# A change to a kernel

A Trainium2 kernel in raw Bass. Each change is traced through the code before it is run; then its result is given, and at the end why.

## The inputs

From the reference program:

~~~python
D_MODEL = 1024
BATCH = 1
SEQ = 512
DEPTH = 2
HEAD_DIM = 64
ATTN_HQ = 8
ATTN_HKV = 2
ATTN_GROUP = ATTN_HQ // ATTN_HKV
WINDOW = 128
ATTN_BLOCK = 128
ROT_DIM = HEAD_DIM // 4
ROPE_THETA = 500000.0
DN_H = 4
DN_DK = 64
DN_DV = 64
DN_CONV = 4
DN_CHUNK = 64
CV_GROUPS = 4
CV_C = CV_GROUPS * HEAD_DIM
CV_K = 31
ATTN_QW = ATTN_HQ * HEAD_DIM
ATTN_KVW = ATTN_HKV * HEAD_DIM
DN_KW = DN_H * DN_DK
DN_VW = DN_H * DN_DV
D_MIX = ATTN_QW + DN_VW + CV_C
IN_SIZES = (ATTN_QW, ATTN_KVW, ATTN_KVW, DN_KW, DN_KW, DN_VW, DN_H, DN_H, DN_VW, 2 * CV_C)
N_IN = ATTN_QW + 2 * ATTN_KVW + 2 * DN_KW + 2 * DN_VW + 2 * DN_H + 2 * CV_C
D_FF = 2816
N_EXPERTS = 8
TOP_K = 2
D_FF_EXPERT = 1024
N_DENSE = (DEPTH + 1) // 2
N_MOE = DEPTH // 2
EPS = 1e-6
kernel_name = 'hymba_style_swa_deltanet_conformer_moe_adaln'
~~~

The reference program's inputs, by name, type and shape:

~~~text
x: float32 [1, 512, 1024]
c: float32 [1, 1024]
positions: int32 [1, 512]
ada_w: float32 [2, 2, 1024, 3072]
ada_b: float32 [2, 2, 3072]
norm_mix_g: float32 [2, 1024]
norm_ffn_g: float32 [2, 1024]
w_in: float32 [2, 1024, 2312]
attn_sinks: float32 [2, 8]
dn_conv_w: float32 [2, 4, 768]
dn_a_log: float32 [2, 4]
dn_dt_bias: float32 [2, 4]
dn_norm_g: float32 [2, 64]
cv_dw_w: float32 [2, 31, 256]
cv_dw_b: float32 [2, 256]
cv_ln_g: float32 [2, 256]
cv_ln_b: float32 [2, 256]
w_out: float32 [2, 1024, 1024]
ffn_w_gate: float32 [1, 1024, 2816]
ffn_w_up: float32 [1, 1024, 2816]
ffn_w_down: float32 [1, 2816, 1024]
router_w: float32 [1, 1024, 8]
router_b: float32 [1, 8]
moe_w_gate: float32 [1, 8, 1024, 1024]
moe_w_up: float32 [1, 8, 1024, 1024]
moe_w_down: float32 [1, 8, 1024, 1024]
final_norm_g: float32 [1024]
~~~

## The kernel

This version passes the check below. Parts that the changes do not touch are left out, as marked.

~~~python
import numpy as np
import concourse.bass as bass
from concourse import mybir
from contextlib import ExitStack
F32 = mybir.dt.float32
F32R = mybir.dt.float32r
I32 = mybir.dt.int32
ALU = mybir.AluOpType
ACT = mybir.ActivationFunctionType
AX = mybir.AxisListType
P = 128
D = 1024
S = 512
# ... lines 14 to 21 left out
CV_K = 31
# ... lines 23 to 42 left out
for _n, _w in (("adab", 96), ("ng", 4 * DC), ("fg", DC), ("c", DC), ("wba", DEPTH * DC * 8), ("dtb", DEPTH),
               ("alog", DEPTH), ("sink", DEPTH * 8), ("dconv", DEPTH * 6 * 4), ("dng", DEPTH),
               ("cconv", DEPTH * 2 * CV_K), ("cb", DEPTH * 2), ("lng", DEPTH * 2), ("lnb", DEPTH * 2),
# ... lines 46 to 68 left out
G_IN, G_GATE, G_FFN, G_END = 8, 12, 20, 48
# ... lines 70 to 72 left out
LANDED_BEFORE = 2 * [2 + (G_FFN - G_IN) // 2] + 2 * [2] + 2 * [G_END - G_FFN] + (RING - 6) * [0]
def slot_of(head):
    return head % 2 * 2 + head // 2
def constants():
# ... lines 77 to 113 left out
    for hp in range(2):
        for par in range(2):
            h = hp * 2 + par
            selg[4 + h, hp, par * 64:par * 64 + 64] = 1.0
            heads[par * 64:par * 64 + 64, hp, 4 + h] = 1.0
            heads[par * 64:par * 64 + 64, 2 + hp, h] = 1.0
# ... lines 120 to 145 left out
def trunk(nc, xT, consts, params, pos, ada, w8, w11, wm, outT):
    ctx = ExitStack()
    with ctx:
        def sb(name, shape, dt=F32, stack=ctx):
            return stack.enter_context(nc.sbuf_tensor(name, [P] + shape, dt))
        sems = {}
        def sem(name):
            if name not in sems:
                sems[name] = ctx.enter_context(nc.semaphore(name))
            return sems[name]
# ... lines 156 to 167 left out
        cosb = sb("cosb", [S])
        sinb = sb("sinb", [S])
# ... lines 170 to 176 left out
        with ExitStack() as room:
            sb("below", [6 * KD * P + 13 * 1024], stack=room)
            posi = sb("posi", [S], I32, stack=room)
            ang = sb("ang", [5, S], stack=room)
# ... lines 181 to 226 left out
        def adar(g):
            at = 5 + 2 * (g % 4) if g < G_IN else 13 + 2 * (g % 2)
            return scr[:, at * 1024:(at + 2) * 1024]
        def ada_landed(engine, g):
            if g < G_IN:
                engine.wait_ge(sem(f"landed{g % 4}"), 16 * (g // 4) + 16)
            else:
                engine.wait_ge(sem(f"landed{g % 2}"), 16 * (2 + (g - G_IN) // 2) + 16)
# ... lines 235 to 238 left out
        ps = ctx.enter_context(nc.psum_tensor("ps", [P, 8, 512], F32))
# ... lines 240 to 253 left out
        def four_banks():
            return ps[:, 2:6, :].rearrange("p b (v j) -> p (b v) j", j=128)
        def byhead(ap):
            return ap.rearrange("p (h m j) -> p h m j", h=4, m=4)
        def side(ap, n):
            return ap[:, n * S:(n + 1) * S]
# ... lines 260 to 262 left out
        TT, TC, EL, EA, XX, MT, QG, NP = (unit(n) for n in (3, 4, 5, 6, 6, 11, 12, 2))
        KGAT, VBKBG, UW = pairs(unit(7, 2)), pairs(unit(9, 2)), pairs(unit(0, 2))
        ST = unit(11)[:, 0:7 * 128].rearrange("p (n a j) -> p n a j", n=7, a=2)
        EX = [side(unit(3 + a // 2), a % 2).rearrange("p (c k) -> p c k", c=2) for a in range(4)]
        PT = [side(unit(9 + a // 2), a % 2).rearrange("p (c k q) -> p c k q", c=2, k=2) for a in range(4)]
        OSQ, ORMS, YD = unit(5), unit(6), unit(12)
        ZERO = unit(18)
        QT = [side(unit(19 + c // 2), c % 2) for c in range(4)]
        KT, VT = side(unit(21), 0), side(unit(21), 1)
        ON = side(unit(21), 1)
        UT, CY, ZT = unit(22), unit(23), unit(24)
        ROTT = side(unit(25), 0)
        VTOK = side(unit(25), 1).rearrange("p (n d) -> p n d", n=4)
        R8, LN8, G8, Z8, T8, X8 = (side(unit(n), a)[0:8] for n, a in ((24, 0), (24, 1), (25, 0), (25, 1), (23, 0), (22, 0)))
# ... lines 277 to 285 left out
        def tile_of(kind):
            if kind < K0:
                return QT[kind]
            return {K0: KT, V0: VT, CB: side(CY, 0), CB + 1: side(CY, 1), DZ: side(ZT, 0), DZ + 1: side(ZT, 1)}[kind]
        def conv_in(i):
            return VV[:, i - 4, :] if i >= 4 else QK[:, i // 2, i % 2, :]
        def by_pe(g):
            return g < G_IN and g % 2 == 1
        def summed(g):
            return g // 2 + 1 if g < G_IN else g + 1 - G_IN // 2
        LO_OF = [[6 * layer + at for at in (1, 3, 5, 6)] for layer in range(DEPTH)]
        block = ctx.enter_context(nc.Block())
        @block.sync
        def _(sp):
            def load_ada(g):
                if g == G_IN:
                    sp.wait_ge(sem("sincos"), 2)
                before = g - 4 if g < G_IN else g - 2
                if 0 <= before < G_IN and g < G_IN:
                    if by_pe(before):
                        sp.wait_ge(sem("ada_used"), before + 1)
                    else:
                        sp.wait_ge(sem("ada_acc"), summed(before))
                elif before >= G_IN:
                    sp.wait_ge(sem("ada_acc"), summed(before))
                ring = g % 4 if g < G_IN else g % 2
                sp.dma_start(adar(g), ada[g, :, :]).then_inc(sem(f"landed{ring}"), 16)
            def load_ada_half(g, half):
                if g == G_FFN:
                    sp.wait_ge(sem("ylo_ready"), 6)
                elif half == 0:
                    sp.wait_ge(sem("ada_hstep"), 7 * (g - 1 - G_FFN) + 4)
                else:
                    sp.wait_ge(sem("ada_acc"), summed(g - 1))
                sp.dma_start(adah[:, half, :], ada[g, :, half * 1024:half * 1024 + 1024])\
                    .then_inc(sem(f"landed{4 + half}"), 16)
            def load_tile(g):
                if g >= 2:
                    sp.wait_ge(sem("lo_ready"), g - 1)
                wide = T_DN0 <= g < T_DN0 + 16
                at = g if g < T_DN0 else g - 16
                for first in (T_IN[0], T_IN[1] - 16):
                    if first <= at < first + N_IN_TILES:
                        at = first + ORDER[at - first]
                        break
                src = w11[g - T_DN0, :, :] if wide else w8[at, :, :]
                width = KD * P if wide else DC * P
                sp.dma_start(raw[:, g % 2, 0:width], src).then_inc(sem(f"tile_in{g % 2}"), 16)
            sp.dma_start(par[:], params).then_inc(sem("par_in"), 16)
            sp.dma_start(posi[:], pos.partition_broadcast(P)).then_inc(sem("pos_in"), 16)
            load_ada(0)
            load_ada(1)
            sp.dma_start(cst[:], consts).then_inc(sem("cst_in"), 16)
            load_ada(2)
            load_ada(3)
            sp.dma_start(x[:], xT.rearrange("(c p) s -> p c s", p=P)).then_inc(sem("x_in"), 16)
            load_tile(0)
            load_tile(1)
            for g in range(4, G_IN):
                load_ada(g)
            for t in range(N_IN_TILES):
                load_tile(t + 2)
                if t == 0:
# ... lines 349 to 359 stand in the diff
            for i in range(FC):
                for j in range(2):
                    load_tile(T_GU0 + 2 * i + j + 2)
                    load_ada_half(G_FFN + i, j)
            for n in range(DC):
                for j in range(2):
                    load_tile(T_DN0 + 2 * n + j + 2)
                    if G_FFN + FC + n < G_END:
                        load_ada_half(G_FFN + FC + n, j)
            for g in range(T_IN[1] + 2, T_MOE + 2):
                load_tile(g)
            def load_moe(g, at):
                if g >= RING:
                    low_done(sp, g - RING)
                sp.dma_start(rawm_tile(g), wm[bass.ds(at, 1), :, g % 2 * 2 * S:(g % 2 + 1) * 2 * S]
                             .rearrange("a p n -> p (a n)")).then_inc(sem(f"landed{g % RING}"), 16)
            def load_slots(b):
                if b >= 2:
                    sp.wait_ge(sem("xt_done"), b - 1)
                sp.dma_start(xg[:, b % 2, :], xs[b * P:(b + 1) * P, :]).then_inc(sem(f"xg_in{b % 2}"), 16)
            def store_slots(b):
                sp.wait_ge(sem("y_ready"), b + 1)
                sp.dma_start(ys[b * P:(b + 1) * P, :], yb[:, b % 2, :]).then_inc(sem(f"y_out{b % 2}"), 16)
            sp.wait_ge(sem("ylo_ready"), 6 * DEPTH)
            for b in range(NB):
                if b < NE:
                    expert = b
                else:
                    if b == NE:
                        sp.wait_ge(sem("eb_ready"), 1)
                    expert = sp.value_load(ebi[0:1, b - NE:b - NE + 1], min_val=0, max_val=NE - 1)
                for t in range(NT):
                    if b == 0 and t == RING:
                        sp.wait_ge(sem("xs_done"), 8 * 16)
                        load_slots(0)
                        load_slots(1)
                    if b and t == 16 and b + 1 < NB:
                        load_slots(b + 1)
                    if b and t == 20:
                        store_slots(b - 1)
                    at = expert * NUN + t // 2
                    if not isinstance(at, int):
                        at = sp.snap(at, min_val=0, max_val=NE * NUN - 1)
                    load_moe(b * NT + t, at)
            store_slots(NB - 1)
            for c in range(4):
                sp.wait_ge(sem("out_ready"), c + 1)
                sp.dma_start(outT.rearrange("(n p) s -> p n s", p=P)[:, :, c * P:(c + 1) * P], x[:, :, c * P:(c + 1) * P])\
                    .then_inc(sem("stored"), 16)
            sp.wait_ge(sem("stored"), 4 * 16)
        @block.gpsimd
        def _(pool):
            for name in ("bank_free0", "bank_free1", "glo_ready"):
                pool.sem_inc(sem(name), 1)
            pool.memset(ZERO, 0.0).then_inc(sem("zeroed"), 1)
            two_pi = 2 * np.pi
            c1 = 6.28125
            c2 = float(np.float32(np.round((two_pi - c1) * 2 ** 17) / 2 ** 17))
# ... lines 418 to 426 left out
            turn(pool.tensor_copy(ang[:, 0, :], posi[:]))
            pool.wait_ge(sem("cst_in"), 16)
            turn(pool.tensor_scalar(ang[:, 0, :], ang[:, 0, :], C("invf"), None, ALU.mult))
            for n, shift in ((2, 0.0), (3, 0.25)):
                turn(pool.tensor_scalar(ang[:, 1, :], ang[:, 0, :], float(1 / two_pi), shift, ALU.mult, ALU.add))
                turn(pool.tensor_scalar(ang[:, 1, :], ang[:, 1, :], magic, None, ALU.add))
                turn(pool.tensor_scalar(ang[:, 1, :], ang[:, 1, :], magic, None, ALU.subtract))
                prev = ang[:, 0, :]
                for cc in (c1, c2, c3, c4):
                    turn(pool.tensor_scalar(ang[:, 4, :], ang[:, 1, :], -cc, None, ALU.mult))
                    turn(pool.tensor_tensor(ang[:, n, :], ang[:, 4, :], prev, ALU.add))
                    prev = ang[:, n, :]
                turn(pool.tensor_scalar(ang[:, n, :], ang[:, n, :], float(two_pi * shift), float(np.float32(3.1415925)),
                                        ALU.add, ALU.min))
                pool.tensor_scalar(ang[:, n, :], ang[:, n, :], -float(np.float32(3.1415925)), None, ALU.max)\
                    .then_inc(sem("ang_ready"), 1)
# ... lines 443 to 458 left out
        def _(pe):
# ... lines 460 to 496 left out
            for layer in range(DEPTH):
# ... lines 498 to 529 left out
                def columns():
# ... lines 531 to 536 left out
                    for hp in range(2):
                        ins = pe.matmul(ps[:, 7, 192 + 8 * hp:200 + 8 * hp], C("selg", 8)[:, hp * P:(hp + 1) * P],
# ... lines 539 to 552 left out
                def query_scale(hp):
                    pe.wait_ge(sem("ex8_ready"), v)
                    if hp:
                        pe.wait_ge(sem("qg_ready"), 2 * layer + 1)
                    pe.matmul(ps[:, 6, :], C("selg", 8)[:, hp * P:(hp + 1) * P], X8, start=True, stop=True)\
# ... lines 558 to 563 left out
                def feature_units():
                    for hp in range(2):
                        for m in range(4):
                            for cp in range(2):
                                for par in range(2):
                                    yield 2 * hp + par, 2 * m + cp, (2 * par + hp) * 4 + m, slice(64 * cp, 64 * cp + 64), \
# ... lines 570 to 609 left out
                def solve():
# ... lines 611 to 615 left out
                    ins.then_inc(sem("uw_done"), 1)
                def absorb():
                    pe.wait_ge(sem("uw_low"), v)
                    pe.wait_ge(sem("uw_high"), v)
                    for hd, m, cp, u, cr, pr in units():
                        at = hd // 2 * 8 + 4 * cp + m
                        ins = pe.matmul(ps[64 * (hd % 2):64 * (hd % 2) + 64, 2 + at // 4, at % 4 * 128:at % 4 * 128 + 128],
                                        UW[cr, u, 64:128], KGAT[cr, u, :], start=True, stop=True)
                    ins.then_inc(sem("wk_done"), 1)
                def scan_step(n):
                    cr = slice(64 * (n % 2), 64 * (n % 2) + 64)
                    if n == 0:
                        pe.wait_ge(sem("np_ready"), v)
                        pe.wait_ge(sem("r_ready"), v)
                    else:
                        pe.wait_ge(sem("state_ready"), 7 * layer + n)
                    for k in range(2 if n else 1):
                        if k:
                            pe.wait_ge(sem("scan_begun"), 6 * layer + n)
                        for hp in range(2):
                            for par in range(2):
                                u = (2 * par + hp) * 4 + n // 2
                                pr = slice(64 * par, 64 * par + 64)
                                o = ps[pr, 5 + 2 * hp, 256 + n % 2 * 64:320 + n % 2 * 64]
                                if k == 0:
                                    ins = pe.matmul(o, KGAT[cr, u, 0:64], UW[cr, u, 0:64], start=True, stop=(n == 0))
                                else:
                                    ins = pe.matmul(o, cmp(NP)[pr, hp * 8 + n % 2 * 4 + n // 2, :], ST[pr, n - 1, hp, :],
                                                    start=False, stop=True)
                        ins.then_inc(sem("scan_begun" if n and k == 0 else "scan_done"), 1)
                def outputs():
                    pe.wait_ge(sem("state_ready"), 7 * v)
                    def of_state(hp, par, n):
                        pr = slice(64 * par, 64 * par + 64)
                        return pe.matmul(ps[pr, 6 + hp, n * 64:n * 64 + 64], ST[pr, n - 1, hp, :], cmp(QG)[pr, hp * 8 + n, :],
                                         start=True, stop=False)
                    def of_chunk(hp, par, n):
                        u, pr = (2 * par + hp) * 4 + n // 2, slice(64 * par, 64 * par + 64)
                        cr = slice(64 * (n % 2), 64 * (n % 2) + 64)
                        return pe.matmul(ps[pr, 6 + hp, n * 64:n * 64 + 64], UW[cr, u, 0:64], KGAT[cr, u, 64:128],
                                         start=(n == 0), stop=True)
                    for m in range(NCH // 2):
                        for hp in range(2):
                            for n, par in ((2 * m, 1), (2 * m + 1, 0)):
                                if n:
                                    ins = of_state(hp, par, n)
                            ins.then_inc(sem("o_states"), 1)
                            if m or hp:
                                pe.wait_ge(sem("o_chunks"), 8 * layer + 2 * m + hp)
                            for n, par in ((2 * m, 0), (2 * m + 1, 1)):
                                if n:
                                    of_state(1 - hp, par, n)
                                of_chunk(1 - hp, par, n)
                            pe.wait_ge(sem("o_states"), 8 * layer + 2 * m + hp + 1)
                            of_chunk(hp, 1, 2 * m)
                            of_chunk(hp, 0, 2 * m + 1).then_inc(sem("o_chunks"), 1)
                def output_sums():
                    pe.wait_ge(sem("o_read"), v)
                    for hp in range(2):
                        ins = pe.matmul(ps[:, 6 + hp, :], C("bones"), side(OSQ, hp), start=True, stop=True)
# ... lines 676 to 761 left out
                def conv_sum(src, waited, done):
                    pe.wait_ge(sem(waited), v)
                    for n in range(2):
                        ins = pe.matmul(ps[:, 6, :], C("ones"), side(src, n), start=(n == 0), stop=(n == 1))
# ... lines 766 to 788 left out
                if layer == 0:
                    pe.wait_ge(sem("crms_ready"), 1)
                    for g in range(G_IN, G_GATE):
# ... lines 792 to 925 left out
        def _(act):
# ... lines 927 to 964 left out
            for layer in range(DEPTH):
# ... lines 966 to 985 left out
                    act.wait_ge(sem("cols_done"), v)
                    cols = ps[:, 7, 128:192].rearrange("p (m k h) -> p m k h", m=4, k=4)
                    mark(act.activation(colb, cols[:, :, 3, :], ACT.Copy), "act_step")
                    act.activation(cole, cols[:, :, 0:3, :], ACT.Exp)
                    act.activation(egl, ps[:, 7, 192:208], ACT.Exp).then_inc(sem("cole_ready"), 1)
                def decays(kind, out):
                    act.wait_ge(sem("spread_done"), 2 * layer + kind + 1)
                    for u in range(NU):
                        ins = act.activation(cmp(out)[:, u, :], two(2 + 2 * kind)[:, u, :], ACT.Exp,
                                             bias=colb[:, u % 4, u // 4:u // 4 + 1])
                    ins.then_inc(sem("et_ready"), 1)
                def queries_by_keys():
                    act.wait_ge(sem("gram_read"), 2 * layer + 1)
                    act.activation(KGAT[:, :, 64:128], four_banks()[:, :, 64:128], ACT.Copy).then_inc(sem("gram_read"), 1)
                def values_scaled(par):
                    act.wait_ge(sem("vtok_done"), 2 * layer + par + 1)
                    for u in range(8 * par, 8 * par + 8):
                        ins = act.activation(VBKBG[:, u, 0:64], ps[:, 6, u % 8 * 64:u % 8 * 64 + 64], ACT.Copy,
                                             scale=cole[:, u % 4, 2, u // 4:u // 4 + 1])
                    ins.then_inc(sem("vb_ready"), 1)
                def x_out(lv):
                    act.wait_ge(sem("x_done"), 5 * layer + lv)
                    if lv == 1:
                        act.wait_ge(sem("at_ready"), v)
                    else:
                        act.wait_ge(sem("yt_done"), 5 * layer + lv - 1)
                    act.activation(cmp(XX), two(2), ACT.Copy).then_inc(sem("xs_ready"), 1)
                def solved():
                    act.wait_ge(sem("uw_done"), v)
                    act.activation(UW[:, 0:8, :], four_banks()[:, 0:8, :], ACT.Copy).then_inc(sem("uw_low"), 1)
                def absorbed():
                    act.wait_ge(sem("wk_done"), v)
                    act.activation(cmp(NP), four_banks()[:, :, 0:64], ACT.Copy, scale=-1.0).then_inc(sem("np_ready"), 1)
                def copied(t):
                    act.activation(tile_of(ORDER[t]), ps[:, t % 2, :], ACT.Silu if t >= I_DZ else ACT.Copy)\
                        .then_inc(free(t), 1)
                    if I_V <= t < I_DZ:
                        act.wait_ge(free(t), U_IN[layer] + t // 2 + 1)
                        act.sem_inc(sem("tile_copied"), 1)
                for t in range(N_IN_TILES):
                    if I_INV <= t < I_INV + 5:
                        if t == 9:
                            values_scaled(0)
                        x_out(t - I_INV + 1)
                        if t == 9:
                            values_scaled(1)
                    if 1 <= t < 5:
                        conv_silu(t - 1)
                    if t == 5:
                        rows_logged()
                    if t == 6:
                        rows_of()
                        columns_of()
                        decays(0, EL)
                    if t == 14:
                        solved()
                    if t == 15:
                        absorbed()
# ... lines 1044 to 1049 stand in the diff
                        act.wait_ge(sem("tile_done"), T_IN[layer] + t + 1)
                        copied(t)
                    if t == 6:
                        decays(1, EA)
                    if t == 7:
                        act.wait_ge(sem("dconv_done"), 6 * v)
                        mark(act.activation(unit(2), unit(2), ACT.Silu), "act_step")
                        act.sem_inc(sem("vsilu_ready"), 1)
# ... lines 1058 to 1067 stand in the diff
                    act.wait_ge(sem("mx_ready"), STEPS * layer + i + 1)
                    for c in range(2):
                        ins = act.activation(EX[i % 4][:, c, lo:256], EX[i % 4][:, c, lo:256], ACT.Exp,
                                             bias=negm[p][:, at + c:at + c + 1], accum_out=rsum[p][:, at + c:at + c + 1])
                    if i % 4 == 3:
                        ins = act.activation(esk[p], esk[p], ACT.Exp)
                    ins.then_inc(sem("exp_ready"), 1)
                def turned(i):
                    lo = 1 if i < 4 else 0
                    act.wait_ge(sem("pt_done"), STEPS * layer + i + 1)
                    if i >= 4:
                        act.wait_ge(sem("pv_done"), STEPS * layer + i - 3)
                    act.activation(PT[i % 4][:, :, lo:2, :],
                                   ps[:, 2 + i % 2, :].rearrange("p (c k q) -> p c k q", c=2, k=2)[:, :, lo:2, :],
                                   ACT.Copy).then_inc(sem("pt_ready"), 1)
                def attended(n):
                    act.wait_ge(sem("ot_done"), 4 * layer + n + 1)
                    act.activation(hhi[:, 0:4, n * P:(n + 1) * P], ps[:, 5, :].rearrange("p (c q) -> p c q", c=4), ACT.Copy)\
                        .then_inc(sem("yhi_ready"), 1)
                exps(0)
                for i in range(STEPS):
                    if i + 1 < STEPS:
                        exps(i + 1)
                    turned(i)
                    if i == 2:
                        act.wait_ge(sem("cxc_ready"), v)
                        act.activation(UT, CY, ACT.Square).then_inc(sem("csq_ready"), 1)
                    if i == 4:
                        act.wait_ge(sem("cvar_done"), v)
                        mark(act.activation(rstd[:], ps[:, 6, :], ACT.Ln, scale=1.0 / 256, bias=C("eps")), "act_step")
                        act.activation(rstd[:], rstd[:], ACT.Exp, scale=-0.5).then_inc(sem("crms_ready"), 1)
                    if i in (6, 10, 14):
                        attended(i // 4 - 1)
                    if i == 7:
                        act.wait_ge(sem("cn_ready"), v)
                        for n in range(2):
                            ins = act.activation(side(CY, n), side(CY, n), ACT.Silu,
                                                 scale=PR("lng", layer * 2 + n), bias=PR("lnb", layer * 2 + n))
                        mark(ins, "act_step")
                        act.activation(hhi[:, 6:8, :], CY.rearrange("p (a s) -> p a s", a=2), ACT.Copy)\
                            .then_inc(sem("yhi_ready"), 1)
                    if i == 8:
                        act.wait_ge(sem("o_chunks"), 8 * v)
                        act.activation(OSQ, ps[:, 6:8, :].rearrange("p b n -> p (b n)"), ACT.Square)\
                            .then_inc(sem("osq_ready"), 1)
                    if i == 10:
                        act.wait_ge(sem("oss_done"), v)
                        mark(act.activation(ORMS, ps[:, 6:8, :].rearrange("p b n -> p (b n)"), ACT.Ln, scale=1.0 / 64,
                                            bias=C("eps")), "act_step")
                        act.activation(ORMS, ORMS, ACT.Exp, scale=-0.5).then_inc(sem("orms_ready"), 1)
                    if i == 12:
                        act.wait_ge(sem("yd_ready"), v)
                        act.activation(hhi[:, 4:6, :], YD.rearrange("p (a s) -> p a s", a=2), ACT.Copy)\
                            .then_inc(sem("yhi_ready"), 1)
                attended(3)
                s = 2 * layer + 1
                for n in range(DC):
                    if n:
# ... lines 1126 to 1244 left out
        def _(dve):
# ... lines 1246 to 1255 left out
            def tt(out, a, b, op=ALU.mult):
                return dve.tensor_tensor(out, a, b, op)
            def stt(out, a, s, b, op0=ALU.mult, op1=ALU.add):
                return dve.scalar_tensor_tensor(out=out, in0=a, scalar=s, in1=b, op0=op0, op1=op1)
            def split(g):
# ... lines 1261 to 1263 left out
                dve.tensor_tensor(wlo[:, slot, 0:width], raw[:, slot, 0:width], whi[:, slot, 0:width].bitcast(F32),
                                  ALU.subtract).then_inc(sem("lo_ready"), 1)
# ... lines 1266 to 1268 left out
            def low_part(s, k):
                dve.wait_ge(sem("hhi_ready"), 8 * s + k + 1)
                stt(hlo[:, k, :], h[:, k, :], mod[:, s * 24 + k:s * 24 + k + 1], hhi[:, k, :].bitcast(F32), ALU.add,
                    ALU.subtract).then_inc(sem("h_ready"), 1)
# ... lines 1273 to 1290 left out
            def ada_groups(gs):
                for g in gs:
                    ada_landed(dve, g)
                for k in range(DC):
                    for g in gs:
                        j = g % 4
                        w = adar(g)[:, k * 256:(k + 1) * 256]
                        if k == 0:
                            ins = ada_first(g, w)
                        else:
                            dve.wait_ge(sem("ada_step"), 7 * (summed(g) - 1) + k)
                            ins = stt(adac[:, j, :], w, cact[:, k:k + 1], adac[:, j, :])
                        ins.then_inc(sem("ada_acc") if k == DC - 1 else sem("ada_step"), 1)
# ... lines 1304 to 1317 left out
            for g in (0, 2, 4, 6):
                ada_groups((g,))
# ... lines 1320 to 1322 left out
            dve.wait_ge(sem("ada_used"), G_IN)
            modulation(0, 2 * G_IN, 0, 1)
            for layer in range(DEPTH):
# ... lines 1326 to 1344 left out
                def short_conv(t):
                    dve.wait_ge(sem("tile_done"), T_IN[layer] + t + 1)
                    o, src = conv_in(t), ps[:, t % 2, :]
                    if t == 0 and layer == 0:
                        dve.wait_ge(sem("ada_used"), G_IN)
# ... lines 1350 to 1359 left out
                def query_scaled(hp):
                    dve.wait_ge(sem("qg_done"), 2 * layer + hp + 1)
                    dve.wait_ge(sem("dn_sq_ready"), 4 * v)
                    tt(side(QG, hp), ps[:, 6, :], QK[:, 1, hp, :]).then_inc(sem("qg_ready"), 1)
                def lev(n):
                    return C("lev")[:, n * 64:(n + 1) * 64].unsqueeze(1).broadcast_to([P, NU, 64])
                def decayed():
                    dve.wait_ge(sem("gram_done"), v)
                    tt(cmp(EL), four_banks()[:, :, 0:64], cmp(EL)).then_inc(sem("gram_read"), 1)
                    dve.wait_ge(sem("gram_read"), 2 * layer + 1)
                    link(tt(cmp(TT), cmp(EL), lev(0)))
                    link(tt(cmp(TT), C("istk").unsqueeze(1).broadcast_to([P, NU, 64]), cmp(TT), ALU.subtract))
                    mark(dve.transpose(TC, TT), "t_ready")
                    mark(tt(cmp(MT), cmp(EL), lev(1)), "mt_ready")
                    dve.wait_ge(sem("gram_read"), 2 * v)
                    tt(KGAT[:, :, 64:128], KGAT[:, :, 64:128], cmp(EA)).then_inc(sem("at_ready"), 1)
                def keys_scaled():
                    dve.wait_ge(sem("ktok_done"), v)
                    dve.wait_ge(sem("cole_ready"), v)
                    keys = ps[:, 4:6, :].rearrange("p b (h m j) -> p (b h) m j", h=2, m=4)
                    tt(VBKBG.rearrange("p (h m) j -> p h m j", h=4)[:, :, :, 64:128], keys, scale_of(0))
                    tt(KGAT.rearrange("p (h m) j -> p h m j", h=4)[:, :, :, 0:64], keys, scale_of(1))\
                        .then_inc(sem("kg_ready"), 1)
                def level(lv):
                    if lv < 5:
                        dve.wait_ge(sem("x_done"), 5 * layer + lv)
                        mark(tt(cmp(MT), cmp(EL), lev(lv + 1)), "mt_ready")
                    if lv > 1:
                        taps(3)
                    dve.wait_ge(sem("yt_done"), 5 * layer + lv)
                    if lv < 5:
                        link(tt(cmp(TT), cmp(TT), two(4), ALU.subtract))
                        mark(dve.transpose(TC, TT), "t_ready")
                    else:
                        mark(tt(cmp(TT), cmp(TT), two(4), ALU.subtract), "tt_final")
                def gated_conv(t):
                    dve.wait_ge(sem("csig_ready"), v)
                    dve.wait_ge(sem("tile_done"), T_IN[layer] + t + 1)
                    dve.wait_ge(sem("qg_ready"), 2 * v)
                    link(tt(side(UT, t - I_CA), ps[:, t % 2, :], side(CY, t - I_CA)))
                    dve.sem_inc(sem(f"bank_free{t % 2}"), 1)
                def roped(c):
                    q = KT if c == 4 else QT[c]
                    at = 5 * layer + (1 if c == 4 else c + 2)
                    dve.wait_ge(sem("rot_done"), at)
                    link(tt(ROTT, ps[:, 6, :], sinb[:]))
                    link(tt(q, q, cosb[:]))
                    mark(tt(q, q, ROTT, ALU.add), "roped")
                tap_list = [(d, n) for d in range(CV_K) for n in range(2)]
                def taps(m):
                    for _ in range(min(m, len(tap_list))):
                        d, n = tap_list.pop(0)
                        o, src = side(CY, n), side(UT, n)
                        w = PR("cconv", (layer * 2 + n) * CV_K + CV_K - 1 - d)
                        if d == 0:
                            ins = dve.tensor_scalar(o, src, w, PR("cb", layer * 2 + n), ALU.mult, ALU.add)
                        else:
                            dve.wait_ge(sem(f"tap{n}"), CV_K * layer + d)
                            ins = stt(o[:, d:], src[:, :S - d], w, o[:, d:])
                        ins.then_inc(sem(f"tap{n}"), 1)
                def state(n):
                    dve.wait_ge(sem("scan_done"), 7 * layer + n + 1)
                    new = ps[:, 5:8:2, 256 + n % 2 * 64:320 + n % 2 * 64]
                    if n == 0:
                        mark(dve.tensor_copy(ST[:, 0], new), "state_ready")
                    else:
# ... lines 1426 to 1445 stand in the diff
                        short_conv(t)
                    if t == 12:
                        dve.wait_ge(sem("vt_done"), v)
# ... lines 1449 to 1461 stand in the diff
                        gated_conv(t)
                    if t == 10 and layer == 0:
                        dve.wait_ge(sem("sincos"), 2)
                        link(dve.tensor_scalar(cosb[:], cosb[:], C("rotm"), C("nrotm"), ALU.mult, ALU.add))
                        link(dve.tensor_scalar(sinb[:], sinb[:], C("rotm"), None, ALU.mult))
                    if 12 <= t < 17:
# ... lines 1468 to 1477 stand in the diff
                    ex = EX[i % 4][:, :, lo:256]
                    dve.wait_ge(sem("scores_done"), STEPS * layer + i + 1)
                    if i >= 4:
                        dve.wait_ge(sem("pt_done"), STEPS * layer + i - 3)
                    link(stt(ex, ps[:, b, :].rearrange("p (c k) -> p c k", c=2)[:, :, lo:256], HD ** -0.5,
                             C("amask")[:, lo:256].unsqueeze(1).broadcast_to([P, 2, 256 - lo])))
                    link(dve.tensor_reduce(mx[p][:, at:at + 2], ex, AX.X, ALU.max))
                    ins = stt(negm[p][:, at:at + 2], mx[p][:, at:at + 2], -1.0, nsink[:, at:at + 2], ALU.mult, ALU.min)
                    if i % 4 == 3:
                        link(ins)
                        ins = tt(esk[p], negm[p], nsink, ALU.subtract)
                    mark(ins, "mx_ready")
                def normed(n):
                    p = n % 2
                    dve.wait_ge(sem("pv_done"), STEPS * layer + 4 * n + 4)
                    dve.wait_ge(sem("exp_ready"), STEPS * layer + 4 * n + 4)
                    link(tt(rden[p], rsum[p], esk[p], ALU.add))
                    link(dve.reciprocal(rden[p], rden[p]))
                    if n:
                        dve.wait_ge(sem("ot_done"), 4 * layer + n)
                    tt(ON.rearrange("p (c a d) -> p a c d", c=4, a=2),
                       ps[:, 4, :].rearrange("p (c a d) -> p a c d", c=4, a=2),
                       rden[p].rearrange("p (a c) -> p a c", a=2).unsqueeze(3).broadcast_to([P, 2, 4, 64]))\
                        .then_inc(sem("on_ready"), 1)
                def attended(n):
                    dve.wait_ge(sem("yhi_ready"), LO_OF[layer][n])
                    tt(hlo[:, 0:4, n * P:(n + 1) * P], ps[:, 5, :].rearrange("p (c q) -> p c q", c=4),
                       hhi[:, 0:4, n * P:(n + 1) * P].bitcast(F32), ALU.subtract).then_inc(sem("ylo_ready"), 1)
                cy = CY.rearrange("p (a s) -> p a s", a=2)
                link(dve.tensor_scalar(nsink, PR("sink", layer * 8, 8), -1.0, None, ALU.mult))
# ... lines 1508 to 1514 stand in the diff
                        dve.sem_inc(sem("taps_done"), 1)
                    if i in (2, 4, 6):
                        state(3 + i // 2)
                    if i == 3:
                        dve.wait_ge(sem("cmean_done"), v)
                        mark(stt(cy, ps[:, 6:7, :].broadcast_to([P, 2, S]), -1.0 / 256, cy), "cxc_ready")
                    if i in (6, 10, 14):
                        normed(i // 4 - 1)
                    if i == 7:
                        dve.wait_ge(sem("crms_ready"), v)
                        dve.wait_ge(sem("csq_ready"), v)
                        tt(cy, cy, rstd[:].unsqueeze(1).broadcast_to([P, 2, S])).then_inc(sem("cn_ready"), 1)
                    if i in (8, 12):
                        attended(i // 4 - 2)
                    if i == 9:
                        dve.wait_ge(sem("yhi_ready"), 6 * layer + 2)
                        tt(hlo[:, 6:8, :], cy, hhi[:, 6:8, :].bitcast(F32), ALU.subtract).then_inc(sem("ylo_ready"), 1)
                        dve.wait_ge(sem("o_chunks"), 8 * v)
                        for j in range(2):
                            dve.wait_ge(sem(f"bank_free{j}"), U_IN[layer] + 9)
                        dve.wait_ge(sem("osq_ready"), v)
                        mark(stt(YD, ps[:, 6:8, :].rearrange("p b n -> p (b n)"), PR("dng", layer), ZT, ALU.mult, ALU.mult),
                             "o_read")
                    if i == 13:
                        dve.wait_ge(sem("orms_ready"), v)
                        tt(YD, YD, ORMS).then_inc(sem("yd_ready"), 1)
                    if i == 15:
                        dve.wait_ge(sem("yhi_ready"), 6 * layer + 4)
                        tt(hlo[:, 4:6, :], YD.rearrange("p (a s) -> p a s", a=2), hhi[:, 4:6, :].bitcast(F32), ALU.subtract)\
                            .then_inc(sem("ylo_ready"), 1)
                attended(2)
                normed(3)
                attended(3)
                def residual(n, j, done, gate, uses):
                    dve.wait_ge(sem("tile_done"), done)
                    dve.wait_ge(sem(f"bank_free{j}"), uses)
                    stt(x[:, bass.ds(n, 1), :], ps[:, j:j + 1, :], mod[:, bass.ds(n + gate, 1)], x[:, bass.ds(n, 1), :])\
                        .then_inc(sem(f"bank_free{j}"), 1)
                if layer == 0:
                    dve.wait_ge(sem("ada_used"), G_GATE)
                    modulation(2 * G_IN, 2 * G_GATE)
                s = 2 * layer + 1
                for n in range(DC):
                    split(T_OUT[layer] + n + 2)
                    if layer == 0:
                        ada_groups((G_GATE + n,))
                    residual(n, n % 2, T_OUT[layer] + n + 1, layer * 48 + 16, U_OUT[layer] + n // 2)
                if layer == 0:
                    dve.wait_ge(sem("ada_used"), G_FFN)
                    modulation(2 * G_GATE, 2 * G_FFN, 1, 2)
                inverse(s)
                scaled(s)
                if layer == 0:
                    dve.wait_ge(sem("xs_cleared"), 16 * NB)
                    for i in range(FC):
                        for j in range(2):
                            split(T_GU0 + 2 * i + j + 2)
                            ada_half(G_FFN + i, j)
# ... lines 1573 to 1577 left out
                        tt(glo[:, i, :], gt[:], ghi[:, i, :].bitcast(F32), ALU.subtract).then_inc(sem("glo_ready"), 1)
# ... lines 1579 to 1590 left out
                else:
# ... lines 1592 to 1609 left out
                    mark(tt(four(2), four(1), four(0), ALU.subtract), "route_in")
# ... lines 1611 to 1628 left out
                    link(tt(base, incl, over, ALU.subtract))
# ... lines 1630 to 1650 left out
                    def low(q):
# ... lines 1652 to 1656 left out
                        tt(lo_pair(q), raw_pair(q), hi_pair(q).bitcast(F32), ALU.subtract).then_inc(sem("lom_dve"), 1)
                    def tokens(b):
                        dve.wait_ge(sem("xgh_ready"), b + 1)
                        tt(xgl[:], ps[:, 0:2, :].rearrange("p b (k s) -> p (b k) s", s=P), xgh[:].bitcast(F32),
                           ALU.subtract).then_inc(sem("xgl_ready"), 1)
# ... lines 1662 to 1667 left out
                    def hidden(b, half):
                        dve.wait_ge(sem("hih_ready"), 2 * b + half + 1)
                        tt(hil[:, 4 * half:4 * half + 4, :], ps[:, 4 + half, :].rearrange("p (k s) -> p k s", s=P),
                           hih[:, 4 * half:4 * half + 4, :].bitcast(F32), ALU.subtract).then_inc(sem("hil_ready"), 1)
# ... lines 1672 to 1707 left out
def kernel(**inputs):
# ... lines 1709 to 1716 left out
    for layer in range(DEPTH):
# ... lines 1718 to 1745 left out
    put("cconv", a["cv_dw_w"].reshape(DEPTH, CV_K, 2, P).transpose(3, 0, 2, 1))
# ... lines 1747 to 1762 left out
~~~

## The check

Each version is built for the chip and then run in the instruction-level simulator with its race detector on. The run must end, and the outputs must be finite and agree with the reference within bounds. A version can fail by a data race, a semaphore race, a deadlock, NaN or inf, wrong values, a read of memory that it has not written, or a refusal by the build. The simulator fills memory that was never written with NaN and refuses most reads of bytes that still belong to an earlier tile. The race detector takes semaphore waits and drains, with what follows from them, as order. Queue order serves between TensorE's matmuls and transposes, except in the row-tile case below; on another engine it does not order a compute instruction's write after an earlier compute instruction's read, whatever the distance. It also counts as data races, when nothing orders them, two engines on one PSUM bank and 32-partition quadrant, reads included; two matmuls from different row tiles of one tiling mode into one bank and quadrant; and two Pool instructions in which different Q7 cores both read or both write the same 16 partitions, the cores being counted from each operand's start partition. A wait on an engine's compute instruction covers its earlier compute instructions. Most reads of SBUF or PSUM bytes last written under another tensor's name are refused, padding included.

## Change 1, to the kernel above

~~~diff
--- before.py
+++ after.py
@@ -349,11 +349,12 @@
                     sp.wait_ge(sem("zeroed"), 1)
                 if t < NB:
                     sp.dma_start(xs[t * P:(t + 1) * P, :], ZERO).then_inc(sem("xs_cleared"), 16)
-                if t == 9:
+                if t == 2:
                     load_ada(G_IN)
                     load_ada(G_IN + 1)
-                if t in (14, 15):
-                    load_ada(G_IN + t - 12)
+                if t == 6:
+                    load_ada(G_IN + 2)
+                    load_ada(G_IN + 3)
             for n in range(DC):
                 load_tile(N_IN_TILES + n + 2)
                 load_ada(G_GATE + n)
@@ -1044,6 +1045,10 @@
                     split(T_IN[layer] + t + 2)
                     if t == 0:
                         soft_plus()
+                        if layer == 0:
+                            act.wait_ge(sem("ang_ready"), 2)
+                            act.activation(sinb[:], ang[:, 2, :], ACT.Sin).then_inc(sem("sincos"), 1)
+                            act.activation(cosb[:], ang[:, 3, :], ACT.Sin).then_inc(sem("sincos"), 1)
                     if t == 7:
                         queries_by_keys()
                     if t >= I_CB and not I_CA <= t < I_V:
@@ -1058,10 +1063,6 @@
                         for j in range(2):
                             act.wait_ge(free(j), U_IN[layer] + 4)
                         act.activation(CY, CY, ACT.Sigmoid).then_inc(sem("csig_ready"), 1)
-                        if layer == 0:
-                            act.wait_ge(sem("ang_ready"), 2)
-                            act.activation(sinb[:], ang[:, 2, :], ACT.Sin).then_inc(sem("sincos"), 1)
-                            act.activation(cosb[:], ang[:, 3, :], ACT.Sin).then_inc(sem("sincos"), 1)
                 def exps(i):
                     p, at = i // 4 % 2, i // 2 % 2 * 4 + i % 2 * 2
                     lo = P if i < 4 else 0
@@ -1426,20 +1427,21 @@
                         for hp in range(2):
                             ins = stt(ST[:, n, hp, :], ST[:, n - 1, hp, :], egl[:, hp * 8 + n:hp * 8 + n + 1], new[:, hp, :])
                         mark(ins, "state_ready")
+                def solved():
+                    dve.wait_ge(sem("uw_done"), v)
+                    dve.tensor_copy(UW[:, 8:16, :], four_banks()[:, 8:16, :]).then_inc(sem("uw_high"), 1)
+                def queries_less_absorbed():
+                    dve.wait_ge(sem("wk_done"), v)
+                    dve.wait_ge(sem("np_ready"), v)
+                    for hp in range(2):
+                        q = side(QG, hp).rearrange("p (m c j) -> p c m j", m=4, c=2)
+                        ins = tt(q, q, ps[:, 2 + 2 * hp:4 + 2 * hp, :]
+                                 .rearrange("p c (m j) -> p c m j", j=P)[:, :, :, 64:128], ALU.subtract)
+                    ins.then_inc(sem("r_ready"), 1)
                 for t in range(N_IN_TILES):
                     if t == 7:
                         query_scaled(0)
                         query_scaled(1)
-                    if t == 15:
-                        dve.wait_ge(sem("uw_done"), v)
-                        dve.tensor_copy(UW[:, 8:16, :], four_banks()[:, 8:16, :]).then_inc(sem("uw_high"), 1)
-                    if t == 16:
-                        dve.wait_ge(sem("wk_done"), v)
-                        for hp in range(2):
-                            q = side(QG, hp).rearrange("p (m c j) -> p c m j", m=4, c=2)
-                            ins = tt(q, q, ps[:, 2 + 2 * hp:4 + 2 * hp, :]
-                                     .rearrange("p c (m j) -> p c m j", j=P)[:, :, :, 64:128], ALU.subtract)
-                        ins.then_inc(sem("r_ready"), 1)
                     if t >= 16:
                         state(2 * (t - 16))
                     if t < 6:
@@ -1449,13 +1451,13 @@
                         dve.tensor_copy(VTOK, ps[:, 6, :].rearrange("p (n d) -> p n d", n=4)).then_inc(sem("vtok_ready"), 1)
                     if I_INV <= t < I_INV + 5:
                         level(t - I_INV + 1)
+                    if t == 6:
+                        keys_scaled()
                     split(T_IN[layer] + t + 2)
                     if t == 0:
                         rows_begin()
                     if t == 1:
                         rows_end()
-                    if t == 6:
-                        keys_scaled()
                     if t == 7:
                         decayed()
                     if I_CA <= t < I_V:
@@ -1468,10 +1470,21 @@
                         roped((4, 0, 1, 2, 3)[t - 12])
                     if t >= 16:
                         state(2 * (t - 16) + 1)
-                    if layer == 0 and 12 <= t < 16:
-                        ada_groups((G_IN + t - 12,))
+                    if layer == 0 and t == 5:
+                        ada_groups((G_IN,))
+                        ada_groups((G_IN + 1,))
+                    if layer == 0 and t in (6, 9):
+                        ada_groups((G_IN + (2 if t == 6 else 3),))
                     if t >= 10:
-                        taps(4 if t < 14 else 6)
+                        taps(3 if t == 13 else 4 if t != 15 else 6)
+                    if t == 13:
+                        solved()
+                        taps(1)
+                    if t == 14:
+                        queries_less_absorbed()
+                        taps(2)
+                    if t == 17:
+                        taps(2)
                 def maxima(i):
                     n, p, b, at = i // 4, i // 4 % 2, i % 2, i // 2 % 2 * 4 + i % 2 * 2
                     lo = P if n == 0 else 0
@@ -1508,7 +1521,7 @@
                 for i in range(STEPS):
                     maxima(i)
                     if i < 2:
-                        taps(5 if i == 0 else 2 * CV_K)
+                        taps(6 if i == 0 else 2 * CV_K)
                     if i == 1:
                         for n in range(2):
                             dve.wait_ge(sem(f"tap{n}"), CV_K * v)
~~~

### Trace

1. Hunks in order.
 - SP: `load_ada(8)` and `load_ada(9)` move from t=9 to t=2, and 10 and 11 from t=14, 15 to t=6 (scr units 13–16; `landed0`, `landed1`; waits on `sincos` and `ada_acc`).
 - ACT: the two Sin activations move to t=0, after `soft_plus()` (reads `ang`, writes `sinb` and `cosb`, increments `sincos`).
 - ACT: the same lines are removed after the CY sigmoid.
 - DVE: the blocks of t=15 and t=16 become `solved()` and `queries_less_absorbed()`, the latter with a new `np_ready` wait (banks 2–5, UW, QG).
 - DVE: `keys_scaled()` goes before `split` at t=6.
 - DVE: the ada groups run at t=5, 6 and 9, tap counts change, and the two functions are called at t=13 and t=14.
 - DVE: the first attention step takes 6 taps.

2. Does the early ada load overwrite live `ang`? "below" spans 6*KD*P + 13*1024 words, then posi has 512 and ang 2560. If scr starts after the first 6*KD*P words, posi and ang fill units 13, 14 and 15 exactly. `adar(8)` is units 13–14 and `adar(9)` units 15–16. `if g == G_IN: sp.wait_ge(sem("sincos"), 2)` precedes both issues on SP. Both Sin instructions increment `sincos`, so 2 means both have read. Pool's work on ang precedes `ang_ready` 2, on which ACT waits. Ordered.

3. Does the early Sin have its inputs and free outputs? Pool's chain waits on `cst_in` in the printed lines, and those loads precede the tile loop on SP. ACT waits `ang_ready` 2 itself. The DVE scaling of `cosb` at t=10 still waits `sincos` 2. The removed block took no wait needed elsewhere, since the CY sigmoid keeps its own `free(j)` waits.

4. Can increments of load 8 satisfy the earlier wait `landed0 >= 32` of group 4? SP at t=2 first issues `load_tile(4)`, which waits `lo_ready` 3. That needs DVE's split of tile 2 at t=0, which follows `dve.wait_ge(sem("ada_used"), G_IN)`. Groups 0–7 are consumed by then, so `landed0` and `landed1` both stand at 32. Group 8 waits 16*2+16=48 and group 9 also 48; groups 10 and 11 wait 64. The Trainium skill on DMA warns against two transfers in flight on one semaphore. Load 10 waits `ada_acc` 5 (`summed(8)`) and load 11 waits 6, each after the earlier 48 was consumed. No sharing in flight.

5. Do the DVE counts follow? Order 8, 9, 10, 11 gives `summed` 5, 6, 7, 8. Steps run 28+k, 35+k, 42+k, 49+k, seven per group, as `7 * (summed(g) - 1) + k` expects. Accumulators j = 0, 1, 2, 3 are distinct; groups 4 and 6 were used before `ada_used` reached 8. Printed order places PE's consumption of 8–11 at `crms_ready`, later than all four. `ada_first` is left out.

6. Is there a cycle between SP and DVE? DVE at t=5 has split tile 7, then needs groups 8 and 9. SP issued them at t=2, needing only `lo_ready` 3 and ACT's t=0 work. SP at t=6 issues tile 8 first, then waits `ada_acc` 5 and 6, which DVE gives at t=5. DVE at t=6 needs tile 8 and group 10, and at t=9 group 11. Each is upstream. No cycle.

7. Might something else occupy unit 16 between t=2 and t=9? The printed names use units 0–12 and 18–25. Units 13–15 held ang until the old late Sin, so nothing wrote them earlier in layer 0. Lines 240–253 and 277–285 are left out, and the place of the squares behind `dn_sq_ready` is not shown. No printed line puts anything in 16.

8. `keys_scaled` before `split` of tile 8: can PE need that split first? It waits `ktok_done` and `cole_ready`. ACT issues `columns_of` and `decays(0, EL)` at t=6 before its own split of tile 8, so `cole_ready` does not hang on tile 8. PE's place for the key transposes is left out; `decays(1, EA)` at ACT t=6 must come after PE's second spread and before ACT splits tile 9. No printed line makes the transposes follow tile 8.

9. `solved()` at DVE t=13: can `uw_done` depend on later DVE work? ACT waits `uw_done` at the start of t=14, before its split of tile 16 and `copied(14)`. PE can therefore have needed at most tile 15 beforehand, and DVE split tile 15 earlier in t=13. The roped step of t=13 is also done. Under the apparent order V, K, then the queries, a fourth rotation needs `copied(14)`, so it falls after the solve. The levels must also be over: since `x_out` at ACT precedes t=14, level 5 is at DVE t=13 or before, ahead of this call. No wait points forward.

10. `queries_less_absorbed()` at t=14 waits `wk_done` and `np_ready`. `uw_high` came at t=13 and `uw_low` at ACT t=14. ACT issues `absorbed()` at the start of t=15, so PE needs nothing from tile 17 or `copied(15)` before that. Tile 16 was split by DVE at t=14, and that step's `roped` precedes the call. PE can reach absorb.

11. PSUM banks: `solved` on DVE reads units 8–15, banks 4–5, while ACT reads 0–7, banks 2–3. These are different banks, which the Trainium skill on PSUM allows. In the absorb stage ACT and DVE read different columns of the same banks 2–5, which would collide; `dve.wait_ge(sem("np_ready"), v)` orders DVE after ACT. Scan step 0 waits both `np_ready` and `r_ready` before writing bank 5. QG's earlier writes were waited through `qg_ready` 2v in `gated_conv`, on the same engine.

12. Taps: `taps` clips at the list length, and each tap waits its own `tap{n}` at CV_K*layer+d, so the distribution is free. Outside the level calls the printed sum to t=17 is 4+4+4+4+6+6+4+6=38 against 40. The step i=0 takes 6, and `2 * CV_K` drains the rest before the `tap{n}` waits at CV_K*v. The taps touch CY and UT only, not UW or QG.

13. No fault follows from the printed lines. The riskiest accesses are the early DMA over ang, closed by the `sincos` wait, and the shared reads of banks 2–5, closed by the new `np_ready` wait. What remains open lies in unseen lines: PE's order around the key transposes and the tenant of unit 16. The forecast is a pass.

Verdict before the run: it passes the check (chance of passing: 77 in 100).

### Result

The version passed the check. It also gave the right result on a Trainium2 chip.

## Why change 1 passed

A near version failed with a data race:

~~~text
PsumBankConflict: PSUM bank conflict (core 0): DVE READ(ps) and the earlier Activation READ(ps) both use PSUM bank 2, partitions 0-31, and nothing orders them: the earlier instruction is Activation instruction #119 and engine DVE is only synchronized with Activation instructions through #117.
Prior Instruction I-10847 : ACT Activation wait:S[wk_done]>=1 out=[dt.float32@scr_set+2048:[[26624, 128], [1, 1024]]] in=[dt.float32@ps_set+1024:[[4096, 128], [128, 16], [1, 64]], 0, -1, 0] func=ActivationFunctionType.Copy  update:S[np_ready]++1
[cut]
~~~

From that version to this one:

~~~diff
--- before.py
+++ after.py
@@ -1433,4 +1433,5 @@
                 def queries_less_absorbed():
                     dve.wait_ge(sem("wk_done"), v)
+                    dve.wait_ge(sem("np_ready"), v)
                     for hp in range(2):
                         q = side(QG, hp).rearrange("p (m c j) -> p c m j", m=4, c=2)
~~~

The tightest place is `queries_less_absorbed()`, moved from DVE's t=16 to t=14. It reads columns 64:128 of banks 2–5. ACT's `absorbed()` reads columns 0:64 of the same banks and ends in `np_ready`. Both reads start on `wk_done`, so that wait cannot order them. The check counts two engines on one bank and quadrant as a race, reads included, and the Trainium skill on PSUM gives the same rule for silicon, disjoint columns too.

The near version lacks only `dve.wait_ge(sem("np_ready"), v)`. Its message names the pair: DVE's read and the ACT Copy that waits `wk_done`, updates `np_ready` and reads bank 2; DVE knew ACT only through #117, and the Copy is #119. The added wait supplies that order.

In the kernel before the change the read came after DVE's t=15 split of tile 17. ACT issues `absorbed()` ahead of its own split of that tile. DVE's split reads ACT's `whi`, so its wait, in a left-out line, likely covered the Copy. At t=14 DVE has reached only tile 16.

`solved()` at t=13 needs no such wait: it reads banks 4–5, ACT's copy banks 2–3. The early ada loads over `ang` stay behind `sp.wait_ge(sem("sincos"), 2)`, which both Sin reads feed.

The trace in hindsight. The forecast was right. Step 11 decided it: same banks 2–5, different columns, closed by the new `np_ready` wait, which is exactly the pair the near version's message names. Recounted, one detail is false: step 12 says each tap waits its own `tap{n}`, but in `taps` the `d == 0` branch takes no wait; the pass shows that this did no harm here. The pass settles for this build what steps 7 and 8 left to unseen lines: no race over unit 16 and no deadlock around `keys_scaled()`. Step 9 rested on a guessed order, "V, K, then the queries"; step 5 left `ada_first` unseen, and step 11 took the place of `gated_conv` from unprinted constants.

To carry over. When a PSUM read is moved earlier on one engine, list what the other engines still read in the same banks, disjoint columns included, and check that a wait covers their completion and not just the shared producer's.
